# A change to a kernel

A Trainium2 kernel in raw Bass. Each change is traced through the code before it is run; then its result is given, and at the end why.

## The inputs

From the reference program:

~~~python
D_MODEL = 2048
BATCH = 1
SEQ = 256
DEPTH = 1
DEC_BATCH = 8
DEC_SEQ = 8
PAST_LEN = 2048
PAGE_SIZE = 128
MIX_WIDTH = D_MODEL
POOL_WIDTH = MIX_WIDTH // 2
POOL_WINDOWS = (2, 4, 8, 16)
POOL_GROUPS = len(POOL_WINDOWS)
POOL_GROUP_DIM = POOL_WIDTH // POOL_GROUPS
POOL_CACHE = max(POOL_WINDOWS) - 1
HG_WIDTH = MIX_WIDTH - POOL_WIDTH
HG_HEAD_DIM = 128
HG_HEADS = HG_WIDTH // HG_HEAD_DIM
CHUNK = 16
D_FF = ((8 * D_MODEL // 3 + 255) // 256) * 256
IN_COLS = POOL_WIDTH + 4 * HG_WIDTH
EPS = 1e-6
kernel_name = "hybrid_pool_hgrn2_decode_step"
_drawn_inputs = setup_inputs
def setup_inputs(seed: int = 0) -> dict:
    key = jax.random.key(seed)
    ks = jax.random.split(key, 20)
    nrm = lambda k, s, sc: jax.random.normal(k, s, jnp.float32) * sc
    return {
        "x_prompt": nrm(ks[0], (BATCH, SEQ, D_MODEL), 1.0),
        "x_sample": nrm(ks[1], (DEC_BATCH, DEC_SEQ, D_MODEL), 1.0),
        "cache_pool": nrm(ks[2], (DEPTH, DEC_BATCH, POOL_CACHE, POOL_WIDTH), 1.0),
        "state_hgrn": nrm(ks[3], (DEPTH, DEC_BATCH, HG_HEADS, HG_HEAD_DIM, HG_HEAD_DIM), 0.3),
        "lb_param": nrm(ks[4], (DEPTH + 1, HG_WIDTH), 0.1),
        "norm1": 1.0 + nrm(ks[5], (DEPTH, D_MODEL), 0.02),
        "w_in": nrm(ks[6], (DEPTH, D_MODEL, IN_COLS), D_MODEL ** -0.5),
        "w_pool": nrm(ks[7], (DEPTH, POOL_GROUPS, POOL_GROUP_DIM, POOL_GROUP_DIM), POOL_GROUP_DIM ** -0.5),
        "pool_scale": 1.0 + nrm(ks[8], (DEPTH, POOL_WIDTH), 0.02),
        "hg_norm": 1.0 + nrm(ks[9], (DEPTH, HG_WIDTH), 0.02),
        "w_o": nrm(ks[10], (DEPTH, MIX_WIDTH, D_MODEL), MIX_WIDTH ** -0.5),
        "norm2": 1.0 + nrm(ks[11], (DEPTH, D_MODEL), 0.02),
        "w_gate": nrm(ks[12], (DEPTH, D_MODEL, D_FF), D_MODEL ** -0.5),
        "w_up": nrm(ks[13], (DEPTH, D_MODEL, D_FF), D_MODEL ** -0.5),
        "w_down": nrm(ks[14], (DEPTH, D_FF, D_MODEL), D_FF ** -0.5),
        "norm_f": 1.0 + nrm(ks[15], (D_MODEL,), 0.02),
    }
def setup_inputs(seed=0):
    import zlib
    import numpy as np
    out = dict(_drawn_inputs(seed))
    spreads = {}
    factors = {'pool_scale': 5.481, 'hg_norm': 7.692, 'norm2': 4.665, 'norm_f': 2.739}
    for name, (base, spread) in spreads.items():
        noise = np.random.default_rng([zlib.crc32(name.encode()), seed]).standard_normal(out[name].shape)
        drawn = base * np.exp(spread * noise) if base else spread * noise
        out[name] = __import__('jax').numpy.asarray(drawn.astype(out[name].dtype))
    for name, factor in factors.items():
        out[name] = (out[name] * factor).astype(out[name].dtype)
    return out
~~~

## The kernel

This version passes the check below. Parts that the changes do not touch are left out, as marked.

~~~python
from contextlib import ExitStack
import concourse.bass as bass
from concourse import mybir
F32 = mybir.dt.float32
F32R = mybir.dt.float32r
BF16 = mybir.dt.bfloat16
U32 = mybir.dt.uint32
ALU = mybir.AluOpType
ACT = mybir.ActivationFunctionType
MUL, ADD, SUB = ALU.mult, ALU.add, ALU.subtract
P = 128
D = 2048
KD = D // P
HD = D // 2
TP, NB, TS = 256, 8, 8
NS = NB * TS
HB, HS = NB // 2, NS // 2
N = TP + NS
CH = 128
NC = TP // CH
PW = 1024
WINDOWS = (2, 4, 8, 16)
NG = len(WINDOWS)
GC = PW // NG
CACHE = max(WINDOWS) - 1
HEADS = 8
FF = 5632
KF = FF // P
BLOCKS = 4
KB = KF // BLOCKS
# ... lines 31 to 34 left out
C_ID = 0
# ... lines 36 to 41 left out
U0 = 0
H0 = PW // P
# ... lines 44 to 46 left out
PER_BLOCK = 2 * KB + KD
# ... lines 48 to 67 left out
def hybrid_kernel(nc, cache_pool, state_hgrn, w_in, w_pool, w_o, w_gate, w_up, w_down,
# ... lines 69 to 75 left out
    with ctx:
        def keep(name, shape, dt=F32):
            return ctx.enter_context(nc.sbuf_tensor(name, shape, dt))
        def region(stack, tensors):
            return [stack.enter_context(nc.sbuf_tensor(n, s, d)) for n, s, d in tensors]
# ... lines 81 to 83 left out
        def sem(name):
            return ctx.enter_context(nc.semaphore(name))
        x1 = keep("x_res", [P, KD, N])
# ... lines 87 to 94 left out
        ones = keep("ones_mat", [P, P])
# ... lines 96 to 102 left out
        ystat = keep("y_stat", [P, 4, 3])
# ... lines 104 to 106 left out
        wp, cache_t, st_new = passing([
# ... lines 108 to 111 left out
        zg, sg, zu, hid, sq, acc = passing([(n, [P, N], F32) for n in ("zg", "sg", "zu", "hid", "sq", "acc")])
# ... lines 113 to 115 left out
        with ExitStack() as st:
            region(st, [("pad_ffn", [P, 10 * N], F32)])
            yp, ys = region(st, [("y_prompt", [P, KD, TP], F32), ("y_samples", [P, KD, NS], F32)])
# ... lines 119 to 124 left out
        km = region(early, [(f"km{l}", [P, CH], F32) for l in range(LP)])
        ks = [kx0[:, TP:N]] + [t[:, :] for t in region(early, [(f"ks{l}", [P, NS], F32) for l in range(1, LS + 1)])]
        UW = CACHE + TP + NB * (CACHE + TS)
# ... lines 128 to 133 stand in the diff
        vt, kt = region(late, [("vt", [P, 3, P], F32), ("kt", [P, 2, P], F32)])
        sc, scs = region(late, [("sc", [P, NC, CH], F32), ("scs", [P, P], F32)])
        s0, sn = region(late, [("s0", [P, NB, P], F32), ("sn", [P, NB, P], F32)])
        k3, v3 = region(late, [("k3", [P, 2, P], F32R), ("v3", [3 * HS, 2, P], F32R)])
        vm, = region(late, [("vm", [P, 2, HB, P], F32R)])
# ... lines 139 to 141 left out
        bank = [ctx.enter_context(nc.psum_tensor(f"bank{i}", [P, 512], F32)) for i in range(8)]
        zb, (SA, SB, SC, TV, TK, OT) = bank[:2], bank[2:]
        ident = cst[:, C_ID:C_ID + P]
# ... lines 145 to 152 left out
        raw_loaded = [sem("raw_loaded0"), sem("raw_loaded1")]
        hi_ready, lo_ready, piece_used, unit_read = (sem(n) for n in ("hi_ready", "lo_ready", "piece_used", "unit_read"))
        ident_loaded, masks_loaded, par_loaded, wp_loaded, cache_loaded, s0_loaded = (
            sem(n) for n in ("ident_loaded", "masks_loaded", "par_loaded", "wp_loaded",
                             "cache_loaded", "s0_loaded"))
        x_loaded = [sem(f"x_loaded{chunk}") for chunk in range(len(CHUNKS))]
        w_first = [sem(f"w_first{chunk}") for chunk in range(len(CHUNKS))]
        w2_loaded = [sem("w2_loaded0"), sem("w2_loaded1")]
        first_hi, first_lo, w3_loaded = (sem(n) for n in ("first_hi", "first_lo", "w3_loaded"))
        fill_done, lb_max, lb_exp, lb_ready = (
            sem(n) for n in ("fill_done", "lb_max", "lb_exp", "lb_ready"))
        dve_link, newton_step = sem("dve_link"), sem("newton_step")
# ... lines 165 to 173 stand in the diff
            sem(n) for n in ("zf_tanh", "f_ready", "prod_ready", "q_ready", "qr_ready", "qm_ready", "kx_ready",
                             "km_ready"))
        v_tr, k_tr, vt_ready, kt_ready, vm_ready, sc_mm, sc_put, put_go = (
            sem(n) for n in ("v_tr", "k_tr", "vt_ready", "kt_ready", "vm_ready", "sc_mm", "sc_put", "put_go"))
        v3_hi, v3_lo, k3_lo = (sem(n) for n in ("v3_hi", "v3_lo", "k3_lo"))
        st_mm, s1_ready, s2_ready, s2_stored, sdec_ready, sn_mm, sn_ready, sn_stored = (
            sem(n) for n in ("st_mm", "s1_ready", "s2_ready", "s2_stored", "sdec_ready", "sn_mm", "sn_ready", "sn_stored"))
        o_mm, o_squared, o_std, o_rec, o_scaled, o_back = (
            sem(n) for n in ("o_mm", "o_squared", "o_std", "o_rec", "o_scaled", "o_back"))
        g_act, gated, gm_hi, gm_lo, oss_fill, qm_zero = (
            sem(n) for n in ("g_act", "gated", "gm_hi", "gm_lo", "oss_fill", "qm_zero"))
# ... lines 185 to 193 stand in the diff
                eng.wait_ge(semaphore, value)
        HALF = ((0, 8), (8, 16))
        def first_raw(chunk):
            both = raw[:, :, :].rearrange("p s x -> p (s x)")[:, 2 * CHUNKS[chunk][0] * P:2 * CHUNKS[chunk][1] * P]
            return both.rearrange("p (k u c) -> p k u c", u=2, c=P)
# ... lines 199 to 205 stand in the diff
            m, m0 = n // 2 ** (level + 1), t0 // 2 ** (level + 1)
            return tl[level][:, m0:m0 + m, lo:lo + 2].unsqueeze(3).to_broadcast([P, m, 2, 2 ** level])
        def prod_in(level, which):
# ... lines 209 to 232 left out
            return ap.rearrange("p (m a j) -> p m a j", a=2, j=2 ** level)[:, :, 1, :]
        def kept(u):
            return xsq[:, 12 + u, :]
# ... lines 236 to 249 stand in the diff
                          w_first_two[:, k0:k1, :]).then_inc(w_first[chunk], 16)
        @block.sync
        def _(sp):
# ... lines 253 to 264 left out
            sp.dma_start(cst[:, C_ID:C_ID + P], consts[:, C_ID:C_ID + P]).then_inc(ident_loaded, 16)
            sp.wait_ge(first_lo, 4)
            for p, tiles in enumerate(HALF):
                pool_tile(2, 0, tiles).then_inc(w2_loaded[p], 16)
            sp.wait_ge(first_lo, len(CHUNKS))
            pool_tile(3, 1).then_inc(w3_loaded, 16)
            sp.dma_start(cache_t[:, :], cache_pool[0].rearrange("b t c -> (b t) c")).then_inc(cache_loaded, 16)
            sp.dma_start(cst[:, C_AI:C_END], consts[:, C_AI:C_END]).then_inc(masks_loaded, 16)
            for n in range(U0 + 4, H0):
                sp.wait_ge(lo_ready, 2 * n - 6)
                pool_tile(n, n % 2).then_inc(raw_loaded[n % 2], 16)
                if n == U0 + 4:
                    sp.dma_start(wp[:, :, :, :], w_pool[0].rearrange("g (k p) d -> p g k d", p=P)).then_inc(wp_loaded, 16)
            sp.dma_start(pool_sample[0, :, 0:CACHE - TS, :], cache_pool[0, :, TS:CACHE, :]).then_inc(out_done, 16)
# ... lines 279 to 284 left out
            with sp.Fori(0, BLOCKS) as b:
                with sp.Fori(0, KB) as j:
                    for k, view in enumerate((wg_v, wu_v)):
                        load(F0 + PER_BLOCK * b + 2 * j + k, k, view, (0, KD), (b * KB + j) * P)
# ... lines 289 to 298 stand in the diff
                     after_tile=None, own_bank=None, read=None, width=N):
                after(pe, unit_read, n - 1 if read is None else read)
                last_k = halves[1][1] - 1
                for p, (k0, k1) in enumerate(halves):
                    pe.wait_ge(hi_ready, 2 * n + p - 3)
                    pe.wait_ge(lo_ready, 2 * n + p - 3)
                    for k in range(k0, k1):
                        if tile_wait is not None:
                            tile_wait(k)
                        r_hi, r_lo = rhs(k)
                        cols = slice(k * P, (k + 1) * P)
                        out = (zb[par_] if own_bank is None else own_bank)[:, 0:width]
                        pe.matmul(out, whi[:, par_, cols], r_hi, start=(k == 0), stop=False)
                        pe.matmul(out, whi[:, par_, cols], r_lo, start=False, stop=False)
                        last = pe.matmul(out, wlo[:, par_, cols], r_hi, start=False, stop=(k == last_k))
                        if k == k1 - 1:
                            last.then_inc(piece_used, 1)
                        if after_tile is not None:
                            after_tile(k)
                    if between[p] is not None:
                        between[p]()
            def a_rhs(k):
# ... lines 321 to 333 left out
            for k in range(KD):
                pe.wait_ge(ahi_ready, k + 1)
                pe.wait_ge(alo_ready, k + 1)
                cols = slice(k * P, (k + 1) * P)
# ... lines 338 to 350 left out
            def rms_first():
                pe.wait_ge(fill_done, 3)
                pe.wait_ge(xsq_dve, 5)
                pe.matmul(TK[:, 0:N], ones[:, :], xsq[:, 0, :], start=True, stop=True).then_inc(rms_sum, 1)
            def cache_tiles(g):
# ... lines 356 to 358 left out
                for c in range(2):
                    cols = slice((2 * g + c) * P, (2 * g + c + 1) * P)
                    last = pe.transpose(OT[:, c * P:c * P + NB * CACHE], cache_t[:, cols],
                                        ident[0:NB * CACHE, 0:NB * CACHE])
                last.then_inc(cache_tr, 1)
            def pool_states(g):
                pe.wait_ge(tails_ready, g + 1)
                after(pe, st_copied, g)
                for c in range(2):
# ... lines 368 to 381 stand in the diff
                    cache_tiles(0)
                    rms_first()
            def fourth_end():
                cache_tiles(2)
# ... lines 386 to 396 stand in the diff
            unit(U0 + 3, 1, a_rhs, between=(None, lambda: cache_tiles(1)), after_tile=spread_rms, own_bank=TV, read=0)
            pe.wait_ge(first_kept, 1)
            unit(U0 + 4, 0, a_rhs, between=(None, fourth_end), read=0)
# ... lines 400 to 406 stand in the diff
                pe.transpose(TK[:, 0:P], kp[:, 0:CH], ident)
                pe.transpose(TK[:, P:TP], kp[:, CH:TP], ident)
                pe.transpose(TK[0:NS, TP:TP + P], ks[LS], ident).then_inc(k_tr, 1)
                pe.wait_ge(mp_lo_s, HEADS)
# ... lines 411 to 487 left out
                last.then_inc(sn_mm, 1)
            def rec_back(r):
                pe.wait_ge(o_scaled, r + 1)
# ... lines 491 to 497 stand in the diff
                unit(n, par_, a_rhs, between=(None, lambda: rec_scores(r, n)))
            def state_and_out(n, par_, r):
                unit(n, par_, a_rhs, between=(lambda: rec_state(r), lambda: rec_out(r)))
# ... lines 501 to 508 left out
            def part_of(j, k0, k1, used=0):
                for k in range(k0, k1):
                    if k % 8 == 0:
                        pe.wait_ge(hi_ready, 2 * (O0 + j) + k // 8 - 3)
                        pe.wait_ge(lo_ready, 2 * (O0 + j) + k // 8 - 3)
                    r_hi, r_lo = m_rhs(k)
                    cols = slice(k * P, (k + 1) * P)
                    out = zb[j][:, 0:N]
                    pe.matmul(out, whi[:, j, cols], r_hi, start=(k == 0), stop=False)
                    pe.matmul(out, whi[:, j, cols], r_lo, start=False, stop=False)
                    last = pe.matmul(out, wlo[:, j, cols], r_hi, start=False, stop=(k == KD - 1))
                if used:
                    last.then_inc(piece_used, used)
            own = KD - 1
            pe.wait_ge(unit_read, O0 - 1)
            pe.wait_ge(mp_lo_s, HEADS)
            pe.wait_ge(gm_hi, HEADS - 1)
            pe.wait_ge(gm_lo, HEADS - 1)
            part_of(0, 0, 8, used=1)
            rec_state(HEADS - 1)
# ... lines 529 to 541 stand in the diff
            def a2_tile(k):
                pe.wait_ge(h2_hi, k + 1)
                pe.wait_ge(h2_lo, k + 1)
            def rms_second():
                pe.wait_ge(x1_acc, KD)
                pe.matmul(TV[:, 0:N], ones[:, :], acc[:, :], start=True, stop=True).then_inc(stat_mm, 1)
            def ffn(b, first, final):
                n0 = F0 + PER_BLOCK * b
                if first:
                    unit(n0, 0, a_rhs, between=(rms_second, None), tile_wait=a2_tile)
# ... lines 552 to 555 left out
                nd = n0 + 2 * KB
# ... lines 557 to 559 left out
                unit(nd, 0, h_rhs, HALF_D, tile_wait=h_tile)
# ... lines 561 to 564 left out
                if final:
                    def prompt_rhs(k):
                        return h_hi[:, k, 0:TP], h_lo[:, k, 0:TP]
                    def sample_products(u, k0, k1):
# ... lines 569 to 571 left out
                        if k1 == KB:
                            last.then_inc(tail_mm, 1)
# ... lines 574 to 581 left out
                    pe.wait_ge(x2_acc, KD - 1)
                    prompt_squares(acc, True)
                    pe.wait_ge(last_sq, 1)
                    prompt_squares(sq, False).then_inc(stat_mm, 1)
                    sample_products(0, 5, KB)
                    sample_products(1, 0, 3)
                    pe.wait_ge(y_diag, 1)
                    pe.matmul(SC[:, 0:TP], ones[:, :], zg[:, 0:TP], start=True, stop=True).then_inc(y_spread, 1)
                    sample_products(1, 3, KB)
                    pe.matmul(TK[0:NS, 0:1], acc[:, TP:N], pick[:, 2:3], start=True, stop=False)
                    pe.wait_ge(last_sq, 2)
                    pe.matmul(TK[0:NS, 0:1], sq[:, TP:N], pick[:, 2:3], start=False, stop=False)
                    pe.wait_ge(last_sq, 3)
                    pe.matmul(TK[0:NS, 0:1], zu[:, 0:NS], pick[:, 2:3], start=False, stop=True).then_inc(stat_mm, 1)
                    pe.wait_ge(y_diag, 2)
                    pe.matmul(OT[:, 0:NS], ones[0:NS, :], zg[0:NS, TP:N], start=True, stop=True).then_inc(y_spread, 1)
# ... lines 598 to 602 left out
        def _(act):
            def split_hi(n, par_, halves=HALF):
                act.wait_ge(raw_loaded[par_], 8 * (n - par_) - 16)
                for p, tiles in enumerate(halves):
                    hi_piece(n, par_, p, tiles)
# ... lines 608 to 615 left out
            def square(k0):
# ... lines 617 to 650 left out
            for u in range(2):
                act.wait_ge(piece_used, 2 * u + 2)
                act.activation(kept(u), zb[u][:, 0:N], ACT.Copy).then_inc(first_kept, 1)
# ... lines 654 to 656 left out
            act.activation(xsq[:, 1, :], TK[:, 0:N], ACT.Sqrt, bias=epst[:, 0:1], scale=1.0 / D).then_inc(rms_std, 1)
            act.activation(xsq[:, 2, :], TK[:, 0:N], ACT.Identity, bias=epst[:, 0:1], scale=1.0 / D).then_inc(rms_mean, 1)
            def tail_copy(g):
                act.wait_ge(unit_read, U0 + 2 * g + 2)
                act.wait_ge(cache_in, g + 1)
                after(act, st_tr, g)
                for c in range(2):
                    row = uu[:, g % 2, c, :]
                    act.activation(tails[:, c, 0:NS].rearrange("p (b t) -> p b t", b=NB),
                                   row[:, CACHE + TP:UW].rearrange("p (b t) -> p b t", b=NB)[:, :, CACHE:CACHE + TS],
                                   ACT.Copy)
                    last = act.activation(tails[:, c, NS:], row[:, TP:TP + CACHE], ACT.Copy)
                last.then_inc(tails_ready, 1)
# ... lines 670 to 675 stand in the diff
                    act.wait_ge(pool_mm, j + 1)
                    act.activation(bp_hi[:, j, :], bk[:, 0:N], ACT.Copy, scale=pcol("pool_scale", j)).then_inc(mp_hi_s, 1)
# ... lines 678 to 681 left out
            act.activation(lbt[:, 1:3, :], lbt[:, 1:3, :], ACT.Exp).then_inc(lb_exp, 1)
            tail_copy(1)
# ... lines 684 to 700 stand in the diff
                after(act, kx_ready, (LP + 1) * h)
                after(act, qr_ready, (LP + 1) * h)
                act.wait_ge(zf_tanh, h + 1)
                act.activation(tl[0][:, :, 1:3], zf[:, :].rearrange("p (m a) -> p m a", a=2), ACT.Identity,
                               bias=lbt[:, 3, bass.ds(h, 1)], scale=lbt[:, 5, bass.ds(h, 1)]).then_inc(f_ready, 1)
# ... lines 706 to 718 left out
            def rec_tokens(r):
# ... lines 720 to 722 left out
                sample_rows(k3, TK, (0, 2)).then_inc(kt_ready, 1)
# ... lines 724 to 764 left out
            def gate_split(h):
                act.wait_ge(gated, h + 1)
                act.activation(bh_hi[:, h, :], ga[:, :], ACT.Copy).then_inc(gm_hi, 1)
# ... lines 768 to 783 left out
            state_copy(NG - 1)
            act.wait_ge(st_copied, NG)
            act.dma_start(pool_sample[0, :, CACHE - TS:CACHE, :], st_new[0:NS, :]).then_inc(out_done, 16)
# ... lines 787 to 798 stand in the diff
            with act.Fori(0, HEADS - 1) as i:
                turn(H0 + 4 * i + 4, i + 1, i)
                split_hi(H0 + 4 * i + 8, 0)
# ... lines 802 to 813 left out
            def h2_part(j):
                act.wait_ge(unit_read, O0 + j + 1)
                act.activation(a_hi[:, j, :], x1[:, j, :], ACT.Copy, scale=pcol("norm2", j)).then_inc(h2_hi, 1)
# ... lines 817 to 830 left out
            def ffn(b, first, final):
# ... lines 832 to 849 left out
                nd = n0 + 2 * KB
                def y_prompt(j):
                    act.wait_ge(unit_read, nd + j + 1)
                    act.activation(yp[:, j, :], x1[:, j, 0:TP], ACT.Copy, scale=pcol("norm_f", j)).then_inc(yg_ready, 1)
                def y_sample(j):
                    act.activation(ys[:, j, :], x1[:, j, TP:N], ACT.Copy, scale=pcol("norm_f", j)).then_inc(yg_ready, 1)
                def y_part(j):
                    y_prompt(j)
                    y_sample(j)
                if not final:
# ... lines 860 to 862 left out
                    split_hi(nd + KD - 1, 1, HALF_D)
                    split_hi(nd + KD, 0)
                else:
# ... lines 866 to 898 stand in the diff
            def link(ins):
                links[0] += 1
# ... lines 901 to 905 left out
            def lo_piece(n, par_, p, tiles):
                dve.wait_ge(hi_ready, 2 * n + p - 3)
                cols = slice(tiles[0] * P, tiles[1] * P)
# ... lines 909 to 921 left out
            def split_rest(out_lo, src, out_hi):
                return dve.tensor_tensor(out_lo, src, out_hi.bitcast(F32), SUB)
# ... lines 924 to 986 left out
            dve.wait_ge(pad_zero, 1)
            def u_part(ft):
# ... lines 989 to 998 left out
                dve.tensor_tensor(row[:, CACHE + TP:UW].rearrange("p (b t) -> p b t", b=NB)[:, :, CACHE:CACHE + TS],
                                  z[:, TP:N].rearrange("p (b t) -> p b t", b=NB),
                                  rbc[:, TP:N].rearrange("p (b t) -> p b t", b=NB), MUL).then_inc(unit_read, 1)
            def pool_means(g):
# ... lines 1003 to 1009 stand in the diff
                for c in range(2):
                    def seqs(ap):
                        return ap[:, c, CACHE + TP:UW].rearrange("p (b t) -> p b t", b=NB)[:, :, CACHE:CACHE + TS]
                    dve.scalar_tensor_tensor(out=pooled[:, c, TP:N].rearrange("p (b t) -> p b t", b=NB),
                                             in0=seqs(win), scalar=inv, in1=seqs(uu[:, g % 2]), op0=MUL, op1=SUB)
                dve.scalar_tensor_tensor(out=pooled[:, :, 16:TP], in0=win[:, :, CACHE + 16:CACHE + TP], scalar=inv,
                                         in1=uu[:, g % 2, :, CACHE + 16:CACHE + TP], op0=MUL, op1=SUB)
# ... lines 1017 to 1022 stand in the diff
                    dve.wait_ge(mp_hi_s, j + 1)
                    dve.scalar_tensor_tensor(out=bp_lo[:, j, :], in0=bk[:, 0:N], scalar=pcol("pool_scale", j),
                                             in1=bp_hi[:, j, :].bitcast(F32), op0=MUL, op1=SUB).then_inc(mp_lo_s, 1)
# ... lines 1026 to 1030 left out
            u_part(3)
            dve.wait_ge(masks_loaded, 16)
            lo_piece(U0 + 5, 1, 1, HALF[1])
# ... lines 1034 to 1050 stand in the diff
                after(dve, sdec_ready, h)
                after(dve, kx_ready, (LP + 1) * h)
                for l in range(LP):
# ... lines 1054 to 1058 left out
            def queries(h):
# ... lines 1060 to 1064 left out
                for l in range(LP):
                    n = N if l < LS - 1 else TP
                    dve.wait_ge(qr_ready, (LP + 1) * h + l + 1)
                    if l == LS - 1:
                        dve.tensor_tensor(qm[:, :].rearrange("p (b t) -> p b t", t=QSTEP)[:, :, 0:TS]
                                          .rearrange("p b (a j) -> p b a j", a=2),
                                          blocks_of(qr[l][:, TP:N], l, NS), times(l, NS, 0, TP), MUL).then_inc(qm_ready, 1)
# ... lines 1072 to 1116 left out
            def rec_sample_state(r):
                dve.wait_ge(sn_mm, r + 1)
                dve.wait_ge(sdec_ready, r + 1)
                for i, bk in enumerate((SA, SB)):
                    part = sn[:, 4 * i:4 * i + 4, :]
# ... lines 1122 to 1132 left out
            def rec_gate(r, src):
# ... lines 1134 to 1137 left out
                own = ga[:, TP:N].rearrange("p (g t) -> p g t", t=2 * TS)
                dve.scalar_tensor_tensor(out=own, in0=samples, scalar=pcol("hg_norm", r), in1=own,
                                         op0=MUL, op1=MUL).then_inc(gated, 1)
            def gate_lo(r):
                dve.wait_ge(gm_hi, r + 1)
                split_rest(bh_lo[:, r, :], ga[:, :], bh_hi[:, r, :]).then_inc(gm_lo, 1)
# ... lines 1144 to 1146 left out
            def turn(n, h, r):
# ... lines 1148 to 1160 left out
                queries(h)
                dve.wait_ge(o_back, r + 1)
                rec_gate(r, turned_bank())
# ... lines 1164 to 1172 stand in the diff
            split_lo(H0 + 3, 1)
# ... lines 1174 to 1189 stand in the diff
            scaled(O0 - 1, 1, zf[:, :]).then_inc(unit_read, 1)
            rec_scores(HEADS - 1)
            rec_sample_lo(HEADS - 1)
# ... lines 1193 to 1200 left out
            def mixed_sum(j, k):
                done(O0 + j)
                dve.tensor_tensor(x1[:, j, :], x1[:, j, :], zb[k][:, 0:N], ADD).then_inc(unit_read, 1)
            def mixed_lo(j):
                dve.wait_ge(h2_hi, j + 1)
                dve.scalar_tensor_tensor(out=a_lo[:, j, :], in0=x1[:, j, :], scalar=pcol("norm2", j),
                                         in1=a_hi[:, j, :].bitcast(F32), op0=MUL, op1=SUB).then_inc(h2_lo, 1)
# ... lines 1208 to 1217 left out
            def ffn(b, first, final):
# ... lines 1219 to 1246 left out
                nd = n0 + 2 * KB
# ... lines 1248 to 1272 left out
            dve.wait_ge(x2_acc, KD - 1)
            dve.tensor_tensor(sq[:, 0:TP], x1[:, KD - 1, 0:TP], x1[:, KD - 1, 0:TP], MUL).then_inc(last_sq, 1)
            def factors(rows, cols, nth):
                dve.wait_ge(rms_std, 2 + nth)
                y = ystat[rows, 2, cols]
                link(dve.reciprocal(y, ystat[rows, 0, cols]))
                dve.wait_ge(y_mean, nth)
# ... lines 1280 to 1309 stand in the diff
                dve.tensor_tensor(ys[:, a:b, :], ys[:, a:b, :], OT[:, 0:NS].unsqueeze(1).to_broadcast([P, b - a, NS]),
                                  MUL).then_inc(y_scaled, 1)
        @block.gpsimd
        def _(pool):
            for q in range(2):
                last = pool.memset(uu[:, q, :, 0:CACHE], 0.0)
            last.then_inc(pad_zero, 1)
            pool.wait_ge(newton_step, 3)
            for l in range(LP + 1):
                last = pool.memset(tl[l][:, :, :], 1.0)
            last.then_inc(t_ones, 1)
            steps = 0
            for g, w in enumerate(WINDOWS):
                pool.wait_ge(unit_read, U0 + 2 * g + 2)
                pool.wait_ge(cache_in, g + 1)
                after(pool, pooled_ready, g)
                src, dst, spare, first = uu[:, g % 2], wa, wb, 1
                span = 1
                while span < w:
# ... lines 1329 to 1331 left out
                    if span < w:
                        ins.then_inc(win_step, 1)
# ... lines 1334 to 1337 left out
                    src, dst, spare, first = dst, spare, dst, first + span
# ... lines 1339 to 1346 left out
            def keys(h):
# ... lines 1348 to 1356 left out
                for l in range(LP):
# ... lines 1358 to 1360 left out
                    pool.tensor_tensor(km[l][:, :].rearrange("p (m a j) -> p a m j", a=2, j=2 ** l),
                                       left_halves(src[:, :], l), one, MUL).then_inc(km_ready, 1)
# ... lines 1363 to 1373 left out
                    if l < LS:
                        last = pool.tensor_tensor(blocks_of(ks[l + 1], l, NS), blocks_of(ks[l], l, NS),
                                                  times(l, NS, 2, TP), MUL)
                    last.then_inc(kx_ready, 1)
# ... lines 1378 to 1383 stand in the diff
                rec_sample(h)
            pool.wait_ge(gm_lo, HEADS)
            pool.memset(acc[:, :], 0.0).then_inc(acc_zero, 1)
            pool.wait_ge(acc_zero, 1)
            with pool.Fori(0, KD) as j:
                pool.wait_ge(unit_read, O0 + j + 1)
                pool.tensor_tensor(sq[:, :], x1[:, j, :], x1[:, j, :], MUL).then_inc(x1_sq, 1)
                pool.wait_ge(x1_sq, j + 1)
                pool.tensor_tensor(acc[:, :], acc[:, :], sq[:, :], ADD).then_inc(x1_acc, 1)
                pool.wait_ge(x1_acc, j + 1)
            pool.wait_ge(stat_mm, 1)
            pool.memset(acc[:, :], 0.0).then_inc(acc_zero, 1)
            pool.wait_ge(acc_zero, 2)
            nd = F0 + PER_BLOCK * (BLOCKS - 1) + 2 * KB
            def x2_squares(j, width=N):
                pool.wait_ge(unit_read, nd + j + 1)
                tile = x1[:, j, 0:width] if width < N else x1[:, j, :]
                pool.tensor_tensor(sq[:, 0:width], tile, tile, MUL).then_inc(x2_sq, 1)
                pool.wait_ge(x2_sq, j + 1)
                pool.tensor_tensor(acc[:, 0:width], acc[:, 0:width], sq[:, 0:width], ADD).then_inc(x2_acc, 1)
                pool.wait_ge(x2_acc, j + 1)
            with pool.Fori(0, KD // 2 - 1) as i:
# ... lines 1406 to 1411 stand in the diff
    import numpy as np
    import concourse.bacc as bacc
# ... lines 1414 to 1432 left out
~~~

## The check

Each version is built for the chip and then run in the instruction-level simulator with its race detector on. The run must end, and the outputs must be finite and agree with the reference within bounds. A version can fail by a data race, a semaphore race, a deadlock, NaN or inf, wrong values, a read of memory that it has not written, or a refusal by the build. The simulator fills memory that was never written with NaN and refuses most reads of bytes that still belong to an earlier tile.

## Change 1, to the kernel above

~~~diff
--- before.py
+++ after.py
@@ -128,6 +128,11 @@
         uu, wa, wb, pooled, tails = passing([
             ("uu", [P, 2, 2, UW], F32), ("wa", [P, 2, UW], F32), ("wb", [P, 2, UW], F32), ("pooled", [P, 2, N], F32),
             ("tails", [P, 2, NS + CACHE], F32)])
+        with ExitStack() as st:
+            region(st, [(n, [P, 2, w], F32) for n, w in (("pad_uu", 2 * UW), ("pad_wa", UW), ("pad_wb", UW), ("pad_pooled", N),
+                                                         ("pad_tails", NS + CACHE))])
+            po_hi, po_lo, wp_hi, wp_lo = region(st, [(n, [P, 2, w], F32R) for n, w in (
+                ("po_hi", N), ("po_lo", N), ("wp_hi", GC), ("wp_lo", GC))])
         late = ExitStack()
         vv, = region(late, [("vv", [P, N], F32)])
         tm, qm = region(late, [("tm", [P, 3, P], F32), ("qm", [P, NB * QSTEP], F32)])
@@ -165,9 +170,9 @@
         xsq_act, xsq_dve, first_kept, rms_sum, rms_mean, rms_std, stat_mm = (
             sem(n) for n in ("xsq_act", "xsq_dve", "first_kept", "rms_sum", "rms_mean", "rms_std", "stat_mm"))
         ahi_ready, alo_ready = (sem(n) for n in ("ahi_ready", "alo_ready"))
-        t_ones, tails_ready, sc_zero, acc_zero, pad_zero, cache_tr, cache_in, win_step, win_ready, fix_ready, pooled_ready = (
-            sem(n) for n in ("t_ones", "tails_ready", "sc_zero", "acc_zero", "pad_zero", "cache_tr", "cache_in", "win_step", "win_ready", "fix_ready",
-                             "pooled_ready"))
+        t_ones, tails_ready, sc_zero, qm_clear, acc_zero, pad_zero, cache_tr, cache_in, win_step, win_ready, fix_ready, pooled_ready, po_hi_s, po_lo_s = (
+            sem(n) for n in ("t_ones", "tails_ready", "sc_zero", "qm_clear", "acc_zero", "pad_zero", "cache_tr", "cache_in", "win_step", "win_ready", "fix_ready",
+                             "pooled_ready", "po_hi_s", "po_lo_s"))
         pool_mm, mp_hi_s, mp_lo_s, st_tr, st_copied, out_done = (
             sem(n) for n in ("pool_mm", "mp_hi_s", "mp_lo_s", "st_tr", "st_copied", "out_done"))
         zf_tanh, f_ready, prod_ready, q_ready, qr_ready, qm_ready, kx_ready, km_ready = (
@@ -185,9 +190,9 @@
         x1_sq, x1_acc, h2_hi, h2_lo = (sem(n) for n in ("x1_sq", "x1_acc", "h2_hi", "h2_lo"))
         ffn_mean, gate_act, hid_ready, hid_hi, hid_lo = (
             sem(n) for n in ("ffn_mean", "gate_act", "hid_ready", "hid_hi", "hid_lo"))
-        yg_ready, x2_sq, x2_acc, last_sq, y_mean, y_scaled, y_diag, y_spread, tail_mm, tail_read = (
+        yg_ready, x2_sq, x2_acc, last_sq, y_mean, y_scaled, y_diag, y_spread, tail_mm, tail_read, spread_kept, pool_scaled = (
             sem(n) for n in ("yg_ready", "x2_sq", "x2_acc", "last_sq", "y_mean", "y_scaled", "y_diag", "y_spread", "tail_mm",
-                             "tail_read"))
+                             "tail_read", "spread_kept", "pool_scaled"))
         block = ctx.enter_context(nc.Block())
         def after(eng, semaphore, value):
             if not isinstance(value, int) or value > 0:
@@ -199,7 +204,8 @@
         def side_by_side(w, chunk):
             return w[:, :, CHUNKS[chunk][0] * P:CHUNKS[chunk][1] * P].rearrange("p u (k c) -> p k u c", c=P)
         HALF_D = ((0, 8), (8, KB))
-        Y_PIECES = ((0, 2), (2, 4), (4, 7), (7, 10), (10, 13), (13, 16))
+        DVE_PIECES = ((0, 2), (2, 4), (4, 6), (6, 8), (8, 10))
+        POOL_PIECES = ((10, 12), (12, 14), (14, 16))
         def blocks_of(ap, level, n):
             return ap[:, 0:n].rearrange("p (m a j) -> p m a j", a=2, j=2 ** level)
         def times(level, n, lo, t0=0):
@@ -236,14 +242,10 @@
         def load_x(eng, chunk):
             k0, k1 = CHUNKS[chunk]
             eng.dma_start(x1[:, k0:k1, :], x_turned[:, k0:k1, :]).then_inc(x_loaded[chunk], 16)
-        def store_turned(eng, first):
-            for i in range(first, len(Y_PIECES), 2):
-                a, b = Y_PIECES[i]
-                eng.wait_ge(y_scaled, i + 1)
-                eng.dma_start(yp_turned[:, a:b, :], yp[:, a:b, :]).then_inc(out_done, 16)
-            a, b = HALF[first]
-            eng.wait_ge(y_scaled, len(Y_PIECES) + first + 1)
-            eng.dma_start(ys_turned[:, a:b, :], ys[:, a:b, :]).then_inc(out_done, 16)
+        def store_prompt(eng, scaled_by, nth, piece):
+            a, b = piece
+            eng.wait_ge(scaled_by, nth)
+            eng.dma_start(yp_turned[:, a:b, :], yp[:, a:b, :]).then_inc(out_done, 16)
         def first_weights(eng, chunk):
             k0, k1 = CHUNKS[chunk]
             eng.dma_start(raw[:, :, :].rearrange("p s x -> p (s x)").rearrange("p (k c) -> p k c", c=2 * P)[:, k0:k1, :],
@@ -289,10 +291,16 @@
                 with sp.Fori(0, KD // 2) as j:
                     for k in range(2):
                         load(F0 + 2 * KB + PER_BLOCK * b + 2 * j + k, k, wd_v, (b * KB, KB), (2 * j + k) * P)
-            store_turned(sp, 0)
+            for i, piece in enumerate(DVE_PIECES):
+                store_prompt(sp, y_scaled, i + 1, piece)
+                if 0 < i < 1 + len(POOL_PIECES):
+                    store_prompt(sp, pool_scaled, i, POOL_PIECES[i - 1])
+            for i, (a, b) in enumerate(HALF):
+                sp.wait_ge(y_scaled, len(DVE_PIECES) + i + 1)
+                sp.dma_start(ys_turned[:, a:b, :], ys[:, a:b, :]).then_inc(out_done, 16)
             sp.wait_ge(s2_stored, 16 * HEADS)
             sp.wait_ge(sn_stored, 16 * HEADS)
-            sp.wait_ge(out_done, 16 * (3 + len(Y_PIECES) + len(HALF)))
+            sp.wait_ge(out_done, 16 * (3 + len(DVE_PIECES) + len(POOL_PIECES) + len(HALF)))
         @block.tensor
         def _(pe):
             def unit(n, par_, rhs, halves=HALF, between=(None, None), tile_wait=None,
@@ -368,14 +376,16 @@
                     last = pe.transpose(TK[0:NS + CACHE, c * P:(c + 1) * P], tails[:, c, :], ident)
                 last.then_inc(st_tr, 1)
             def pool_product(g):
-                pe.wait_ge(wp_loaded, 16)
-                pe.wait_ge(pooled_ready, g + 1)
+                pe.wait_ge(po_hi_s, 2 * g + 2)
+                pe.wait_ge(po_lo_s, 2 * g + 2)
                 for ct, bk in enumerate((SA, SB)):
                     if g >= 1:
                         pe.wait_ge(mp_lo_s, 2 * (g - 1) + ct + 1)
+                    cols = slice(ct * P, (ct + 1) * P)
                     for kc in range(2):
-                        last = pe.matmul(bk[:, 0:N], wp[:, g, kc, ct * P:(ct + 1) * P], pooled[:, kc, :],
-                                         start=(kc == 0), stop=(kc == 1))
+                        pe.matmul(bk[:, 0:N], wp_hi[:, kc, cols], po_hi[:, kc, :], start=(kc == 0), stop=False)
+                        pe.matmul(bk[:, 0:N], wp_hi[:, kc, cols], po_lo[:, kc, :], start=False, stop=False)
+                        last = pe.matmul(bk[:, 0:N], wp_lo[:, kc, cols], po_hi[:, kc, :], start=False, stop=(kc == 1))
                     last.then_inc(pool_mm, 1)
             def spread_rms(k):
                 if k == 9:
@@ -386,11 +396,10 @@
                 pool_states(0)
             def fifth_end():
                 pool_states(1)
-                pool_product(0)
             def sixth_mid():
                 cache_tiles(3)
+                pool_product(0)
             def sixth_end():
-                pool_product(1)
                 pool_states(2)
             pe.wait_ge(fill_done, 3)
             unit(U0 + 2, 0, a_rhs, own_bank=SC, read=0)
@@ -400,7 +409,7 @@
             pe.wait_ge(first_kept, 2)
             unit(U0 + 5, 1, a_rhs, between=(None, fifth_end), read=0)
             unit(U0 + 6, 0, a_rhs, between=(sixth_mid, sixth_end))
-            unit(U0 + 7, 1, a_rhs, between=(None, lambda: pool_product(2)))
+            unit(U0 + 7, 1, a_rhs, between=(lambda: pool_product(1), None))
             def rec_scores(r, n):
                 pe.wait_ge(kx_ready, (LP + 1) * (r + 1))
                 after(pe, k3_lo, r)
@@ -491,7 +500,10 @@
                 pe.transpose(OT[:, 0:P], tm[:, 0, :], ident)
                 pe.transpose(OT[:, P:TP], tm[:, 1, :], ident)
                 pe.transpose(OT[:, TP:TP + P], tm[:, 2, :], ident).then_inc(o_back, 1)
-            unit(H0, 0, a_rhs, between=(lambda: pool_states(NG - 1), None))
+            def first_head_mid():
+                pool_states(NG - 1)
+                pool_product(2)
+            unit(H0, 0, a_rhs, between=(first_head_mid, None))
             unit(H0 + 1, 1, a_rhs)
             unit(H0 + 2, 0, a_rhs, between=(lambda: pool_product(NG - 1), None))
             def scored_late(n, par_, r):
@@ -529,13 +541,13 @@
             part_of(0, 8, own)
             rec_out(HEADS - 1)
             pe.wait_ge(unit_read, O0)
-            part_of(1, 0, 10)
+            part_of(1, 0, 7)
             rec_back(HEADS - 1)
-            part_of(1, 10, own)
+            part_of(1, 7, 13)
             pe.wait_ge(gm_hi, HEADS)
             pe.wait_ge(gm_lo, HEADS)
             part_of(0, own, KD, used=1)
-            part_of(1, own, KD, used=2)
+            part_of(1, 13, KD, used=2)
             with pe.Fori(1, KD // 2) as i:
                 for k in range(2):
                     unit(O0 + 2 * i + k, k, m_rhs)
@@ -670,6 +682,12 @@
             def state_copy(g):
                 act.wait_ge(st_tr, g + 1)
                 act.activation(st_new[:, g * TP:(g + 1) * TP], TK[0:NS + CACHE, 0:TP], ACT.Copy).then_inc(st_copied, 1)
+            def pool_split(g):
+                act.wait_ge(wp_loaded, 16)
+                after(act, pool_mm, 2 * g)
+                act.activation(wp_hi[:, :, :], wp[:, g, :, :], ACT.Copy).then_inc(po_hi_s, 1)
+                act.wait_ge(pooled_ready, g + 1)
+                act.activation(po_hi[:, :, :], pooled[:, :, :], ACT.Copy).then_inc(po_hi_s, 1)
             def pool_hi(g):
                 for ct, bk in enumerate((SA, SB)):
                     j = 2 * g + ct
@@ -684,17 +702,19 @@
             cache_copy(2)
             state_copy(0)
             split_hi(U0 + 6, 0)
+            pool_split(0)
             act.wait_ge(raw_loaded[1], 8 * (U0 + 6) - 16)
             hi_piece(U0 + 7, 1, 0, HALF[0])
             state_copy(1)
-            pool_hi(0)
             hi_piece(U0 + 7, 1, 1, HALF[1])
             tail_copy(2)
             cache_copy(3)
+            pool_hi(0)
+            pool_split(1)
+            state_copy(2)
             split_hi(U0 + 8, 0)
             pool_hi(1)
-            state_copy(2)
-            pool_hi(2)
+            pool_split(2)
             def forget(h, n):
                 act.wait_ge(unit_read, n + 1)
                 act.activation(zf[:, :], zf[:, :], ACT.Tanh, scale=0.5).then_inc(zf_tanh, 1)
@@ -787,12 +807,14 @@
             act.dma_start(pool_prompt[0, 0], st_new[NS:NS + CACHE, :]).then_inc(out_done, 16)
             act.wait_ge(t_ones, 1)
             act.activation(warm[:, 0:1], epst[:, 0:1], ACT.Silu)
+            pool_hi(2)
             forget(0, H0)
             split_hi(H0 + 2, 0)
+            pool_split(NG - 1)
             silu_q(0, H0 + 1)
             split_hi(H0 + 3, 1)
             pool_hi(NG - 1)
-            act.wait_ge(sc_zero, 1)
+            act.wait_ge(sc_zero, 5)
             act.dma_start(s0[:, :, :], state_hgrn[0, :, 0, :, :].rearrange("b k v -> k b v")).then_inc(s0_loaded, 16)
             split_hi(H0 + 4, 0)
             act.wait_ge(out_done, 48)
@@ -866,33 +888,40 @@
                     act.wait_ge(s2_stored, 16 * HEADS)
                     act.wait_ge(sn_stored, 16 * HEADS)
                     split_hi(nd + 1, 1, HALF_D)
+                    split_hi(nd + 2, 0, HALF_D)
                     y_part(0)
                     act.activation(warm[:, 1:2], epst[:, 0:1], ACT.Sqrt)
-                    split_hi(nd + 2, 0, HALF_D)
-                    y_part(1)
                     with act.Fori(1, KD // 2 - 1) as j:
                         split_hi(nd + 2 * j + 1, 1, HALF_D)
+                        y_part(2 * j - 1)
+                        split_hi(nd + 2 * j + 2, 0, HALF_D)
                         y_part(2 * j)
-                        split_hi(nd + 2 * j + 2, 0, HALF_D)
-                        y_part(2 * j + 1)
                     split_hi(nd + KD - 1, 1, HALF_D)
+                    y_part(KD - 3)
                     y_prompt(KD - 2)
                     y_prompt(KD - 1)
                     act.wait_ge(stat_mm, 2)
                     act.activation(ystat[:, 0, 0:2], TV[:, 0:2], ACT.Sqrt, bias=epst[:, 0:1]).then_inc(rms_std, 1)
                     act.activation(ystat[:, 1, 0:2], TV[:, 0:2], ACT.Identity, bias=epst[:, 0:1]).then_inc(y_mean, 1)
-                    for u in range(2):
+                    def sample_square(u, square):
                         act.wait_ge(tail_read, u + 1)
-                        y_sample(KD - 2 + u)
+                        act.activation(square, x1[:, KD - 2 + u, TP:N], ACT.Square).then_inc(last_sq, 1)
+                    sample_square(0, sq[:, TP:N])
+                    act.wait_ge(y_spread, 1)
+                    act.activation(sg[:, 0:TP], SC[:, 0:TP], ACT.Copy).then_inc(spread_kept, 1)
+                    y_sample(KD - 2)
+                    sample_square(1, zu[:, 0:NS])
+                    y_sample(KD - 1)
                     act.wait_ge(stat_mm, 3)
                     act.activation(ystat[0:NS, 0, 2:3], TK[0:NS, 0:1], ACT.Sqrt, bias=epst[0:NS, 0:1]).then_inc(rms_std, 1)
                     act.activation(ystat[0:NS, 1, 2:3], TK[0:NS, 0:1], ACT.Identity, bias=epst[0:NS, 0:1])\
                        .then_inc(y_mean, 1)
+                    act.wait_ge(newton_step, 3 * (HEADS + 4))
+                    act.activation(zg[0:NS, TP:N], ident[0:NS, 0:NS], ACT.Copy, scale=ystat[0:NS, 2, 2:3]).then_inc(y_diag, 1)
             ffn(0, True, False)
             with act.Fori(1, BLOCKS - 1) as b:
                 ffn(b, False, False)
             ffn(BLOCKS - 1, False, True)
-            store_turned(act, 1)
         @block.vector
         def _(dve):
             links = [0]
@@ -1003,7 +1032,8 @@
                 win = (wa, wb, wa, wb)[g]
                 inv = 1.0 / WINDOWS[g]
                 dve.wait_ge(win_ready, g + 1)
-                after(dve, pool_mm, 2 * g)
+                after(dve, po_hi_s, 2 * g)
+                after(dve, po_lo_s, 2 * g)
                 dve.tensor_tensor(pooled[:, :, 0:16], win[:, :, CACHE:CACHE + 16],
                                   cst[:, C_IC + 16 * g:C_IC + 16 * g + 16].unsqueeze(1).to_broadcast([P, 2, 16]),
                                   MUL).then_inc(fix_ready, 1)
@@ -1017,6 +1047,11 @@
                 dve.wait_ge(fix_ready, g + 1)
                 dve.tensor_tensor(pooled[:, :, 0:16], pooled[:, :, 0:16], uu[:, g % 2, :, CACHE:CACHE + 16], SUB)\
                    .then_inc(pooled_ready, 1)
+            def pool_split(g):
+                dve.wait_ge(po_hi_s, 2 * g + 1)
+                dve.tensor_tensor(wp_lo[:, :, :], wp[:, g, :, :], wp_hi[:, :, :].bitcast(F32), SUB).then_inc(po_lo_s, 1)
+                dve.wait_ge(po_hi_s, 2 * g + 2)
+                split_rest(po_lo[:, :, :], pooled[:, :, :], po_hi[:, :, :]).then_inc(po_lo_s, 1)
             def pool_lo(g):
                 for ct, bk in enumerate((SA, SB)):
                     j = 2 * g + ct
@@ -1034,17 +1069,19 @@
             pool_means(0)
             u_part(4)
             split_lo(U0 + 6, 0)
+            pool_split(0)
             lo_piece(U0 + 7, 1, 0, HALF[0])
             pool_means(1)
-            pool_lo(0)
             u_part(5)
             lo_piece(U0 + 7, 1, 1, HALF[1])
             lower_bound()
+            pool_lo(0)
             u_part(6)
+            pool_split(1)
             split_lo(U0 + 8, 0)
+            pool_means(2)
             pool_lo(1)
-            pool_means(2)
-            pool_lo(2)
+            pool_split(2)
             u_part(7)
             def products(h):
                 dve.wait_ge(f_ready, h + 1)
@@ -1164,9 +1201,11 @@
                 gate_lo(r)
                 values(n + 2, 0)
             split_lo(H0 + 1, 1)
+            pool_lo(2)
             scaled(H0, 0, zf[:, :]).then_inc(unit_read, 1)
             split_lo(H0 + 2, 0)
             pool_means(NG - 1)
+            pool_split(NG - 1)
             dve.wait_ge(t_ones, 1)
             products(0)
             scaled(H0 + 1, 1, zq[:, :]).then_inc(unit_read, 1)
@@ -1174,16 +1213,12 @@
             pool_lo(NG - 1)
             dve.wait_ge(st_tr, NG)
             dve.wait_ge(pool_mm, 2 * NG)
-            dve.memset(sc[:, :, :], 0.0)
-            dve.memset(qm[:, :], 0.0)
-            dve.memset(vt[:, 2, :], 0.0)
-            dve.memset(k3[3 * HS:P, :, :].bitcast(F32), 0.0)
-            dve.memset(vm[3 * HS:P, :, :, :].bitcast(F32), 0.0)
-            dve.memset(scs[:, :], 0.0).then_inc(sc_zero, 1)
-            dve.wait_ge(sc_zero, 1)
+            dve.memset(qm[:, :], 0.0).then_inc(qm_clear, 1)
+            dve.wait_ge(qm_clear, 1)
             queries(0)
             values(H0 + 2, 0)
             split_lo(H0 + 4, 0)
+            dve.wait_ge(sc_zero, 5)
             with dve.Fori(0, HEADS - 1) as i:
                 turn(H0 + 4 * i + 4, i + 1, i)
                 split_lo(H0 + 4 * i + 8, 0)
@@ -1280,30 +1315,26 @@
                 newtons[0] = 3 * (HEADS + 1 + nth)
                 newton(y, ystat[rows, 1, cols], ystat[rows, 3, cols])
                 return y
-            def sample_tile(u, square):
+            def sample_tile(u):
                 dve.wait_ge(tail_mm, u + 1)
                 new = x1[:, KD - 2 + u, TP:N]
                 dve.tensor_tensor(new, new, (SA, SB)[u][:, 0:NS], ADD).then_inc(tail_read, 1)
-                dve.wait_ge(tail_read, u + 1)
-                dve.tensor_tensor(square, new, new, MUL).then_inc(last_sq, 1)
             def scale_prompt(i):
-                a, b = Y_PIECES[i]
+                a, b = DVE_PIECES[i]
                 dve.tensor_tensor(yp[:, a:b, :], yp[:, a:b, :], SC[:, 0:TP].unsqueeze(1).to_broadcast([P, b - a, TP]),
                                   MUL).then_inc(y_scaled, 1)
             y = factors(slice(0, P), slice(0, 2), 1)
             dve.tensor_tensor(zg[:, 0:TP].rearrange("p (c t) -> p c t", t=P), ident.unsqueeze(1).to_broadcast([P, 2, P]),
                               y.unsqueeze(2).to_broadcast([P, 2, P]), MUL).then_inc(y_diag, 1)
-            sample_tile(0, sq[:, TP:N])
+            sample_tile(0)
             dve.wait_ge(yg_ready, 2 * (KD - 2) + 2)
             dve.wait_ge(y_spread, 1)
-            for i in range(4):
+            for i in range(3):
                 scale_prompt(i)
-            sample_tile(1, zu[:, 0:NS])
+            sample_tile(1)
+            scale_prompt(3)
             scale_prompt(4)
-            y = factors(slice(0, NS), slice(2, 3), 2)
-            dve.tensor_tensor(zg[0:NS, TP:N], ident[0:NS, 0:NS], y.to_broadcast([NS, NS]), MUL).then_inc(y_diag, 1)
-            for i in range(5, len(Y_PIECES)):
-                scale_prompt(i)
+            factors(slice(0, NS), slice(2, 3), 2)
             dve.wait_ge(yg_ready, 2 * KD)
             dve.wait_ge(y_spread, 2)
             for a, b in HALF:
@@ -1378,6 +1409,12 @@
             pool.wait_ge(fill_done, 3)
             pool.wait_ge(masks_loaded, 16)
             keys(0)
+            pool.wait_ge(st_tr, NG)
+            pool.wait_ge(mp_lo_s, HEADS)
+            for n, part in enumerate((vt[:, 2, :], k3[3 * HS:P, :, :].bitcast(F32), sc[:, :, :], scs[:, :],
+                                      vm[3 * HS:P, :, :, :].bitcast(F32))):
+                pool.memset(part, 0.0).then_inc(sc_zero, 1)
+                pool.wait_ge(sc_zero, n + 1)
             rec_sample(0)
             with pool.Fori(1, HEADS) as h:
                 keys(h)
@@ -1406,6 +1443,11 @@
                 for k in range(2):
                     x2_squares(2 * i + k)
             x2_squares(KD - 2, TP)
+            pool.wait_ge(yg_ready, 2 * (KD - 2) + 2)
+            pool.wait_ge(spread_kept, 1)
+            for a, b in POOL_PIECES:
+                pool.tensor_tensor(yp[:, a:b, :], yp[:, a:b, :], sg[:, 0:TP].unsqueeze(1).to_broadcast([P, b - a, TP]),
+                                   MUL).then_inc(pool_scaled, 1)
 INS = ["cache_pool", "state_hgrn", "w_in", "w_pool", "w_o", "w_gate", "w_up", "w_down"]
 OUTS = [(P, KD, TP), (1, 1, CACHE, PW), (1, 1, HEADS, P, P), (1, NB, CACHE, PW), (1, NB, HEADS, P, P), (P, KD, NS)]
 def kernel(**inputs):
~~~

### Trace

1. The diff in order.
   - SBUF: pads reproduce uu, wa, wb, pooled and tails. After them come F32R `po_hi`, `po_lo` [P,2,N] and `wp_hi`, `wp_lo` [P,2,GC].
   - Semaphores: `qm_clear`, `po_hi_s`, `po_lo_s`, `spread_kept`, `pool_scaled` are new.
   - Output pieces: five on DVE (tiles 0-10) and three on Pool (10-16). All y stores move to SP.
   - PE: `pool_product` becomes three F32R products per kc in SA/SB. Products 0, 1, 2 move later, and `part_of(1, ...)` is cut at 7 and 13.
   - ACT and DVE: `pool_split` is added, and `pool_hi`/`pool_lo` move.
   - Zeroing of vt, k3, sc, scs, vm moves to Pool (`sc_zero` reaches 5). DVE keeps qm.
   - Tail: ACT y order shifts, ACT squares the sample tiles, copies SC to `sg`, and builds the second diagonal. Pool scales three pieces.

2. Which bytes do the new tensors share? With UW = 15+256+184 = 455, uu is 7280 bytes, wa and wb 3640 each, pooled 2560, tails 632, so `po_hi` starts about 17,800 bytes past the base and `wp_lo` ends at about 27,000. The late tensors start from the same base, and vm appears to reach this range. Late writers must therefore follow the last pool product. Pool's memsets wait `st_tr, NG` and `mp_lo_s, HEADS`, and the latter follows `pool_mm` 8. The s0 DMA waits `sc_zero, 5`. DVE clears qm after `pool_mm, 2 * NG`. The full SBUF total and lines 139-141 are not printed.

3. Split buffers, g=0: ACT waits `wp_loaded`, writes `wp_hi` (`po_hi_s` 1), waits `pooled_ready` 1, writes `po_hi` (2). DVE waits 1 and 2 and writes the two low parts (`po_lo_s` 2). PE waits both at 2. At g=1 ACT waits `pool_mm` 2, so PE has read the old buffers, and PE's own wait on `po_lo_s` 2 shows DVE has read the old high parts. DVE's low writes follow `po_hi_s` 3 and 4. At g=3 the values are `pool_mm` 6, then 7 and 8. The reuse is ordered.

4. Is `pooled` overwritten early? `pool_means(g)` waits `po_hi_s, 2 * g` and `po_lo_s, 2 * g`, which are exactly the ACT and DVE reads of group g-1. SA and SB are rewritten only after `mp_lo_s` 2(g-1)+ct+1, and that DVE read follows ACT's through `mp_hi_s`.

5. Operands: the slices are [P,2,256] and [P,2,320], both matmul operands are F32R, and N=320 fits one bank. ACT Copy and DVE subtract write the F32R tensors, as the existing weight split does. The six matmuls use start at kc 0 and stop at the last.

6. Can the new order deadlock?
   - ACT `pool_split(0)` needs `pooled_ready` 1, and DVE's `pool_means(0)` stands before `u_part(4)`.
   - PE unit 6 needs `unit_read` 5 and weights already split. Its middle runs `cache_tiles(3)` and product 0, then ACT reaches `cache_copy(3)` and `pool_hi(0)`.
   - `tail_copy(2)` needs `unit_read` 6, given by `u_part(5)`, with no later ACT action in front.
   - Unit 7's middle needs `po` counts 4 and `mp_lo_s` 2. DVE has `pool_lo(0)`, `u_part(6)`, `pool_split(1)`, and ACT's parts precede `state_copy(2)`.
   - H0: product 2 needs 6 and `mp_lo_s` 4. `pool_split(2)` on ACT needs `pooled_ready` 3, which DVE gives before `pool_lo(1)`.
   - ACT `pool_split(3)` needs `pooled_ready` 4. DVE reaches it after `scaled(H0)`, supplied by PE's unit H0, and `split_lo(H0 + 2)`, supplied by ACT earlier.
   No cycle appears in the printed lines.

7. Zeroing: Pool runs `keys(0)`, then the five memsets, each with its own wait. ACT passes `sc_zero` 5 before s0, ahead of its loop. DVE passes it before its loop. `split_lo(H0 + 4)` stands before DVE's wait and needs ACT past 5, but Pool needs `mp_lo_s` 8, already issued by `pool_lo(NG - 1)`. The qm memset is followed by `qm_clear` before `queries(0)`.

8. Projection: `part_of(1, 0, 7)` and `part_of(1, 7, 13)` still meet k=8 with its hi/lo waits. Tiles 13-15 follow. Every k occurs once, and start is at 0 with stop at 15. Increments stay 1+1 and 2.

9. ACT y order: tile 0; the loop j=1 gives 1, 2; j=3 gives 5, 6; j=6 gives 11, 12; then 13, and prompts 14 and 15. The count is 28+2 = 30, matching `2 * (KD - 2) + 2`; the samples bring 32. Tiles 0 to 13 now each stand one weight split later than before, so the weight ring loosens.

10. Tail semaphores: `last_sq` is 1 from DVE, then 2 and 3 from ACT after `tail_read` 1 and 2. DVE's first increment is ordered before through `stat_mm` 2 and `rms_std`. The second factors start at 3*(HEADS+3) and finish at 3*(HEADS+4), the value ACT awaits before `zg[0:NS, TP:N]`. PE reads it after `y_diag` 2. Newton's body is not printed.

11. Stores: `y_scaled` is 5, then 6 and 7 for the halves. `pool_scaled` is 1 to 3 at i = 1, 2, 3. `out_done` is 3+5+3+2 = 13 DMAs, as awaited.

12. Does SC have two readers? ACT waits `y_spread, 1` and copies SC to `sg`. DVE waits the same value and runs `scale_prompt(0)` on SC. Nothing orders these reads, since `spread_kept` is awaited by Pool only. The Trainium skill's PSUM page says ACT and DVE reading one bank and quadrant at once collide on hardware. Both accesses are reads of settled bytes, with PE's one write ordered before each. Values cannot differ in a simulator that does not model the collision, and the check's treatment of read against read is not shown.

13. `sg` itself: Pool reads it after `spread_kept` and `yg_ready` 30, pieces disjoint from DVE's. Pool touches SBUF only.

14. Weighing: counts, reuse and order close everywhere they are printed. The riskiest access is the double read of SC: its shared `y_spread` wait orders the write but not the two reads. This is a genuine hardware hazard, though without a conflicting write. The overlay of `po_hi` by vm is closed by Pool's `mp_lo_s, HEADS` wait. The forecast is a pass, with a bank-conflict report on SC as the main alternative.

Verdict before the run: it passes the check (chance of passing: 62 in 100).

### Result

The version failed with a data race.

~~~text
PsumBankConflict: PSUM bank conflict (core 0): Activation READ(bank4) and the earlier DVE READ(bank4) both use PSUM bank 4, partitions 0-31, and nothing orders them: the earlier instruction is DVE instruction #1194 and engine Activation is only synchronized with DVE instructions through #1191.
Prior Instruction I-5479 : DVE TensorTensor out=[dt.float32@y_prompt_set+1024:[[4096, 128], [1, 512]]] in=[dt.float32@y_prompt_set+1024:[[4096, 128], [1, 512]], dt.float32@bank4_set:[[512, 128], [0, 2], [1, 256]]] op=AluOpType.mult  update:S[y_scaled]++1
Current Instruction I-4169 : ACT Activation wait:S[y_spread]>=1 out=[dt.float32@sg_set:[[320, 128], [1, 256]]] in=[dt.float32@bank4_set:[[512, 128], [1, 256]], 0, 1, 0] func=ActivationFunctionType.Copy  update:S[spread_kept]++1
~~~

## Trying a fix

Step 12 found it: bank4 is SC, I-4169 is ACT's copy to `sg`, and DVE #1194 (I-5479) is a `scale_prompt` read; ACT knows DVE only through #1191. DVE must also wait for `spread_kept`, which already marks the copy's end, before its first scaling.

~~~diff
--- before.py
+++ after.py
@@ -1330,4 +1330,5 @@
             dve.wait_ge(yg_ready, 2 * (KD - 2) + 2)
             dve.wait_ge(y_spread, 1)
+            dve.wait_ge(spread_kept, 1)
             for i in range(3):
                 scale_prompt(i)
~~~

Every DVE read of SC now follows ACT's only copy of it. The wait closes no cycle: before the copy ACT needs `tail_read` 1 and `y_spread` 1, and DVE's `sample_tile(0)` and first diagonal stand ahead of the new wait. `spread_kept` rises once, so no count changes. The message comes from the tail, so little should remain hidden; the second diagonal on ACT and its Newton count are the remaining risk. Chance of passing: 88 in 100.

The patched version passed the check.

The pass confirms that ordering ACT's copy before DVE's scaling removes the reported conflict; the patched version was not run on a chip. The wait cures the fault and keeps Pool's share of the scaling. It gives up the overlap of that copy with DVE's first pieces. "Every DVE read of SC now follows" is too wide: it holds for the tail's spread result, while earlier uses of `SC` lie before the copy.

## Why change 1 failed

The deciding rule is in the message and on the Trainium skill's PSUM page: two engines on one bank and quadrant need an order, reads against reads included. Before change 1 DVE alone read the spread result in `SC`, so PE's `y_spread` was order enough.

A chip would be harmed when the reads overlap. The page reports ScalarE-read with VectorE-read raising `PSUM_COLLISION`, mostly with wrong data. This kernel on a chip: not run.

The trace in hindsight. Step 12 found the right pair and wrote "Nothing orders these reads", then dismissed it with "Values cannot differ in a simulator that does not model the collision" and "the check's treatment of read against read is not shown". It left the checker's rule open and then leaned to one that needs a write. Nothing printed says so, and the PSUM page it cited includes reads against reads.

Step 14 repeated the error with "without a conflicting write", and ranked a fault already followed to an unordered pair below a pass.

The recounts in steps 9, 10 and 11 hold: 30 and 32 for `yg_ready`, 33 to 36 for `newton_step`, 13 DMAs. The trace named no second fault, and the patched version showed none.

To carry over. When a change gives a second engine a read of a PSUM bank in a 32-partition quadrant that another engine also accesses, look for a semaphore ordering it against the other engine's reads as well as writes, whichever columns they touch. A shared wait on the producing matmul orders only the write.
